# A change to a kernel

A Trainium2 kernel in raw Bass. Each change is traced through the code before it is run; then its result is given, and at the end why.

## The inputs

From the reference program:

~~~python
D_MODEL = 1024
BATCH = 1
SEQ = 512
DEPTH = 1
N_META = 16
D_SSD = D_MODEL
D_CONF = D_MODEL
D_MIX = D_SSD + D_CONF
SSD_HEADDIM = 64
SSD_HEADS = D_SSD // SSD_HEADDIM
SSD_GROUPS = 4
SSD_HPG = SSD_HEADS // SSD_GROUPS
SSD_STATE = 128
SSD_CONV = 4
SSD_CHUNK = 128
D_XBC = D_SSD + 2 * SSD_GROUPS * SSD_STATE
CONF_KERNEL = 31
D_IN = D_SSD + D_XBC + SSD_HEADS + 2 * D_CONF
PEER_HEADS = 8
PEER_NKEYS = 128
PEER_EXPERTS = PEER_NKEYS * PEER_NKEYS
PEER_DKEY = 256
PEER_TOPK = 16
PEER_BLOCK = 256
EPS = 1e-5
HEAD_DIM = 64
N_Q_HEADS = 8
N_KV_HEADS = 2
Q_REP = N_Q_HEADS // N_KV_HEADS
ATTN_WIDTH = N_Q_HEADS * HEAD_DIM
KV_WIDTH = N_KV_HEADS * HEAD_DIM
WINDOW = 128
ATTN_BLOCK = 128
N_GMLP_GROUPS = 8
GMLP_WIDTH = D_MODEL - ATTN_WIDTH
GMLP_GROUP_DIM = GMLP_WIDTH // N_GMLP_GROUPS
CHUNK = 128
MIX_WIDTH = ATTN_WIDTH + GMLP_WIDTH
IN_WIDTH = ATTN_WIDTH + 2 * KV_WIDTH + 2 * GMLP_WIDTH
N_EXPERTS = 32
TOP_K = 4
D_FF = D_MODEL
SWIGLU_LIMIT = 7.0
SWIGLU_ALPHA = 1.702
def setup_inputs(seed=0):
    out = dict(first_inputs(seed))
    for name, value in second_inputs(seed + 1).items():
        if name != "x":
            out[name + "_2"] = value
    return out
def setup_inputs(seed=0):
    import zlib
    import numpy as np
    out = dict(_drawn_inputs(seed))
    spreads = {}
    factors = {'ssd_conv_b': 2.778,
     'ssd_D': 10.657,
     'conf_conv_b': 3.146,
     'conf_ln_g': 2.779,
     'conf_ln_b': 5.152,
     'b_in_2': 3.62,
     'sinks_2': 49.815,
     'ln_v_g_2': 6.527,
     'ln_v_b_2': 24.121,
     'b_spatial_2': 4.153,
     'b_router_2': 4.347,
     'b_gate_2': 8.0,
     'b_up_2': 8.0,
     'b_down_2': 6.364,
     'ln2_b_2': 2.852,
     'ssd_norm_w': 2.751,
     'norm_ffn_w': 2.884,
     'b_out_2': 2.699}
    for name, (base, spread) in spreads.items():
        noise = np.random.default_rng([zlib.crc32(name.encode()), seed]).standard_normal(out[name].shape)
        drawn = base * np.exp(spread * noise) if base else spread * noise
        out[name] = __import__('jax').numpy.asarray(drawn.astype(out[name].dtype))
    for name, factor in factors.items():
        out[name] = (out[name] * factor).astype(out[name].dtype)
    return out
~~~

## The kernel

This version passes the check below. Parts that the changes do not touch are left out, as marked.

~~~python
from contextlib import ExitStack
import concourse.bass as bass
from concourse import mybir
F32 = mybir.dt.float32
F32R = mybir.dt.float32r
I32 = mybir.dt.int32
U32 = mybir.dt.uint32
BF16 = mybir.dt.bfloat16
ACT = mybir.ActivationFunctionType
ALU = mybir.AluOpType
AX = mybir.AxisListType
P = 128
D = 1024
KD = D // P
T = 512
M = T // P
META = 16
TA = T + META
HALF = TA // 2
EPS = 1e-5
D_XBC = 2048
HEADS = 16
GROUPS = 4
XT = KD
# ... lines 25 to 32 left out
def chained(eng, sem, start=0):
    n = [start]
    def step(ins):
        n[0] += 1
        ins.then_inc(sem, 1)
        eng.wait_ge(sem, n[0])
    return step
# ... lines 40 to 50 left out
    def sb(self, name, shape, dt=F32):
        return self.ctx.enter_context(self.nc.sbuf_tensor(f"{self.name}_{name}", shape, dt))
    def ps(self, name, shape, dt=F32):
        return self.ctx.enter_context(self.nc.psum_tensor(f"{self.name}_{name}", shape, dt))
    def sem(self, name):
        self.sems.append(self.nc.alloc_semaphore(f"{self.name}_{name}"))
        return self.sems[-1]
    def block(self):
        return self.nc.Block()
# ... lines 60 to 80 left out
def stage_norm_in(nc, c, a):
    with Stage(nc, "norm") as s:
# ... lines 83 to 86 left out
        root = s.sb("root", [P, M + 1])
# ... lines 88 to 91 left out
        cleared, squared, rooted, scaled = (s.sem(n) for n in ("cleared", "squared", "rooted", "scaled"))
        chain, turned, copied, high, low = (s.sem(n) for n in ("chain", "turned", "copied", "high", "low"))
        def part(i):
            m = (M, *range(M))[i // 2]
            n, at = (P, META + m * P) if m < M else (META, 0)
            return n, slice(4 * (i % 2), 4 * (i % 2) + 4), slice(at, at + n)
        with s.block() as block:
            @block.sync
            def _(sp):
                for m in range(M):
                    sp.dma_start(x[:, m, :], tokens(a["x"][0])[:, m, :]).then_inc(loaded[m], 16)
                sp.dma_start(x[0:META, M, :], a["meta_tokens"]).then_inc(loaded[M], 16)
                sp.dma_start(wn[:], a["norm_mix_w"]).then_inc(wn_in, 16)
            @block.scalar
            def _(act):
# ... lines 107 to 115 left out
                for i in range(2 * (M + 1)):
                    n, ks, cols = part(i)
# ... lines 118 to 120 left out
            def _(dve):
# ... lines 122 to 132 left out
                for i in range(2 * (M + 1) + 1):
# ... lines 134 to 140 left out
                    if i >= 1:
                        n, ks, cols = part(i - 1)
# ... lines 143 to 159 left out
def stage_project(nc, c, a):
# ... lines 161 to 174 left out
    with Stage(nc, "proj") as s:
# ... lines 176 to 198 left out
        ps = s.ps("ps", [P, 8, 512])
        w_in_sem = [s.sem(f"w_in{b}") for b in range(RING)]
        high, low, dt_high, dt_low = (s.sem(n) for n in ("high", "low", "dt_high", "dt_low"))
        consts_in = s.sem("consts_in")
        pair_done = s.sem("pair_done")
        sig, a_out, g_ready, conv_end, tapped, chain = (s.sem(n) for n in ("sig", "a_out", "g_ready", "conv_end", "tapped", "chain"))
# ... lines 205 to 219 left out
        with s.block() as block:
# ... lines 221 to 237 left out
            def _(pool):
                for b in range(4):
                    pool.memset(raw[:, b, 0:CONV - 1], 0.0).then_inc(zeroed, 1)
                pool.wait_ge(dt_high, 1)
                pool.tensor_tensor(wdt_lo[:], wdt[:], wdt_hi[:].bitcast(F32), ALU.subtract).then_inc(dt_low, 1)
            @block.tensor
            def _(pe):
                def project_dt():
                    pe.wait_ge(dt_low, 1)
                    pe.wait_ge(*released(DT_JOB - 4))
                    for m in range(M + 1):
                        n, at = (META, 0) if m == 0 else (P, META + (m - 1) * P)
# ... lines 250 to 279 left out
            def _(act):
# ... lines 281 to 286 left out
                def first_tap(i):
                    act.wait_ge(g_ready, i + 1)
                    act.activation(c.yT[:, KD + i, :], gated[:, i % 2, 0:T], ACT.Identity, scale=taps[:, i, 0:1],
                                   bias=cbias[:, i:i + 1])
# ... lines 291 to 296 left out
                for n in range(JOBS):
# ... lines 298 to 312 left out
                    elif kind == "x":
# ... lines 314 to 317 left out
                        act.activation(acc[:, i % 4, :], raw[:, i % 4, 0:TA], ACT.Identity, scale=xtaps[:, i, 0:1],
                                       bias=xbias[:, i:i + 1]).then_inc(raw_tap, 1)
                    elif kind == "z":
                        act.activation(c.zT[:, i, 0:HALF - META], pair(n)[:, 0, META:HALF], ACT.Silu)
                        act.activation(c.zT[:, i, HALF - META:T], pair(n)[:, 1, :], ACT.Silu).then_inc(z_out, 1)
# ... lines 323 to 336 left out
            def _(dve):
# ... lines 338 to 342 left out
                dve.wait_ge(consts_in, 96)
                def dt_start():
                    dve.wait_ge(dt_done, 1)
                    dtp = ps[:, 7, 0:16 * (M + 1)].rearrange("p (m h) -> p m h", m=M + 1)
                    bias = dtb[:].unsqueeze(1).to_broadcast([P, M, HEADS])
# ... lines 348 to 365 left out
                def low_part(n):
                    dve.wait_ge(high, n + 1)
                    dve.tensor_tensor(w_lo[:, n % RING, :, :], w[n % RING], w_hi[:, n % RING, :, :].bitcast(F32),
                                      ALU.subtract).then_inc(low, 1)
# ... lines 370 to 386 left out
                def long_conv(i, part):
# ... lines 388 to 391 left out
                    for k in range(2 + part * SEG, min(2 + part * SEG + SEG, CK)):
                        out = y if k % 2 == 0 else odd[:]
                        if k % 2 in sums:
                            dve.wait_ge(tapped, sums[k % 2])
# ... lines 396 to 406 left out
                taps_done, sums = [0], {}
                for n in range(RING):
                    low_part(n)
                for i in range(ROUNDS):
                    if i < LAST:
                        gate(i)
                    for part in range(ROUND):
# ... lines 414 to 421 left out
                            dt_start()
                        if i == 2 and part == 1:
                            dt_finish()
# ... lines 425 to 481 stand in the diff
        alog = s.sb("alog", [P, HEADS])
        dsk = s.sb("dsk", [P, KD])
        nw = s.sb("nw", [P, KD])
        acs = s.sb("acs", [P, CH, HEADS])
        keep = s.sb("keep", [P, CH, HEADS])
        dec = s.sb("dec", [P, CH, HEADS])
        xdt = s.sb("xdt", [P, HEADS, 64])
        xw = s.sb("xw", [P, HEADS, 64])
        btok = s.sb("btok", [P, GROUPS, P])
        state = s.sb("state", [P, HEADS, 64])
# ... lines 492 to 512 stand in the diff
            @block.sync
            def _(sp):
# ... lines 515 to 526 stand in the diff
                        pe.wait_ge(s_ok, ch)
                    for h in range(2):
# ... lines 529 to 540 stand in the diff
                    pe.wait_ge(b_taken, ch + 1)
                    for g in range(GROUPS):
                        mm = pe.matmul(X[:, g // 2, (g % 2) * 256:(g % 2) * 256 + 256], btok[0:n, g, :],
                                       xw[0:n, 4 * g:4 * g + 4, :].rearrange("p h d -> p (h d)"), start=True, stop=True)
                    mm.then_inc(st_done, 1)
                def decays(n):
# ... lines 547 to 563 stand in the diff
                for n in range(16):
                    ch, g = n // 4 + 1, n % 4
                    if n + 1 < 16:
                        decays(n + 1)
                    pe.wait_ge(w_ok, n + 1)
                    pe.wait_ge(xdt_ok, ch + 1)
                    pe.wait_ge(s_ok, ch)
                    if n >= 2:
                        pe.wait_ge(y_taken, n - 1)
                    for r in range(4):
                        h = 4 * g + r
                        out = Y[64 * (r % 2):64 * (r % 2) + 64, n % 2, (r // 2) * P:(r // 2) * P + P]
                        pe.matmul(out, xdt[:, h, :], lmat[:, n % 2, r, :], start=True, stop=False)
                        mm = pe.matmul(out, state[:, h, :], cw[:, n % 2, r, :], start=False, stop=True)
                    mm.then_inc(y_done, 1)
# ... lines 579 to 595 stand in the diff
                act.activation(dec[:], dec[:], ACT.Exp).then_inc(w_exp, 1)
# ... lines 597 to 620 stand in the diff
                dve.wait_ge(aneg, 1)
                dve.scalar_tensor_tensor(out=c.dta[:], in0=c.dt[:], scalar=-1.0,
# ... lines 623 to 631 stand in the diff
                    n = cols(ch)[1]
                    for h in range(2):
                        dve.wait_ge(x_turned, 2 * ch + h + 1)
                        ins = dve.tensor_tensor(xdt[0:n, 8 * h:8 * h + 8, :],
                                                X[0:n, h, :].rearrange("p (h d) -> p h d", h=8),
                                                c.dt[0:n, ch, 8 * h:8 * h + 8].unsqueeze(2).to_broadcast([n, 8, 64]), ALU.mult)
                        if h == 0:
                            step(ins)
                    ins.then_inc(xdt_ok, 1)
                    dve.wait_ge(xdt_ok, ch + 1)
                    dve.tensor_tensor(xw[0:n, :, :], xdt[0:n, :, :],
                                      keep[0:n, ch, :].unsqueeze(2).to_broadcast([n, HEADS, 64]), ALU.mult).then_inc(xw_ok, 1)
                def take_state(ch):
                    dve.wait_ge(st_done, ch + 1)
                    new = X[:].rearrange("p b (h d) -> p (b h) d", d=64)
# ... lines 647 to 649 left out
                    step(dve.tensor_tensor(state[:], state[:], dec[:, ch, :].unsqueeze(2).to_broadcast([P, HEADS, 64]),
                                           ALU.mult))
                    dve.tensor_tensor(state[:], state[:], new, ALU.add).then_inc(s_ok, 1)
                def prepare(n):
                    ch, g = n // 4 + 1, n % 4
                    at, _ = cols(ch)
                    dve.wait_ge(r_done, n + 1)
                    if n >= 2:
# ... lines 658 to 674 stand in the diff
                prepare(0)
                for n in range(16):
                    ch, g = n // 4 + 1, n % 4
# ... lines 678 to 683 stand in the diff
                        ins = dve.scalar_tensor_tensor(out=c.yT[:, j, at - META:at - META + P],
                                                       in0=c.xbcT[:, j, at:at + P], scalar=dsk[:, j:j + 1],
                                                       in1=Y[:, n % 2, k * P:k * P + P], op0=ALU.mult, op1=ALU.add)
                    step(ins)
                    y = c.yT[:, 2 * g:2 * g + 2, at - META:at - META + P]
                    dve.tensor_tensor(y, y, c.zT[:, 2 * g:2 * g + 2, at - META:at - META + P],
                                      ALU.mult).then_inc(y_taken, 1)
# ... lines 691 to 704 stand in the diff
        w = s.sb("w", [P, RAW, 2, D])
        w_hi = s.sb("w_hi", [P, RING, 2, D], F32R)
        w_lo = s.sb("w_lo", [P, RING, 2, D], F32R)
        y_hi = s.sb("y_hi", [P, RING, 2, T], F32R)
        y_lo = s.sb("y_lo", [P, RING, 2, T], F32R)
        acc = s.ps("acc", [P, M, 2, 512])
        bb = s.sb("bb", [P, D]) if bias is not None else None
        loaded = [s.sem(f"loaded{b}") for b in range(RAW)]
        res_in, bias_in, used, done, y_high, w_high, y_low, w_low, chain = (s.sem(n) for n in (
            "res_in", "bias_in", "used", "done", "y_high", "w_high", "y_low", "w_low", "chain"))
        pairs = kt // 2
        with s.block() as block:
            @block.sync
            def _(sp):
                for q in range(pairs):
                    if q >= RAW:
                        sp.wait_ge(w_low, q - RAW + 1)
                    sp.dma_start(w[:, q % RAW, :, :], rows(w_dram)[:, 2 * q:2 * q + 2, :]).then_inc(loaded[q % RAW], 16)
                    if q == RAW - 1:
                        if resid is not None:
                            sp.dma_start(c.h[:], tokens(resid)).then_inc(res_in, 16)
                        if bias is not None:
                            sp.dma_start(bb[:], bias.to_broadcast([P, D])).then_inc(bias_in, 16)
            @block.scalar
            def _(act):
                for q in range(pairs):
                    if q >= RING:
                        act.wait_ge(used, q - RING + 1)
                    act.activation(y_hi[:, q % RING, :, :], yT[:, 2 * q:2 * q + 2, :], ACT.Copy).then_inc(y_high, 1)
                    act.wait_ge(loaded[q % RAW], 16 * (q // RAW + 1))
                    act.activation(w_hi[:, q % RING, :, :], w[:, q % RAW, :, :], ACT.Copy).then_inc(w_high, 1)
            @block.tensor
            def _(pe):
                for q in range(pairs):
# ... lines 739 to 741 left out
                    for m in range(M):
                        for n in range(2):
                            out, cols = acc[:, m, n, :], slice(n * 512, n * 512 + 512)
# ... lines 745 to 750 left out
                            if q == pairs - 1:
                                mm.then_inc(done, 1)
# ... lines 753 to 755 left out
            def _(dve):
                step = chained(dve, chain)
                for q in range(pairs):
                    r = q % RING
                    dve.wait_ge(y_high, q + 1)
                    dve.tensor_tensor(y_lo[:, r, :, :], yT[:, 2 * q:2 * q + 2, :], y_hi[:, r, :, :].bitcast(F32),
                                      ALU.subtract).then_inc(y_low, 1)
                    dve.wait_ge(w_high, q + 1)
                    dve.tensor_tensor(w_lo[:, r, :, :], w[:, q % RAW, :, :], w_hi[:, r, :, :].bitcast(F32),
                                      ALU.subtract).then_inc(w_low, 1)
# ... lines 766 to 769 left out
                for m in range(M):
                    for n in range(2):
                        dve.wait_ge(done, 2 * m + n + 1)
# ... lines 773 to 777 left out
def stage_token_norm(nc, c, a, name, dst, dstT=None, centre=False, norm=True, row_w=None, row_b=None, col_w=None,
                     save=None, first=None):
    src = c.h
    with Stage(nc, name) as s:
# ... lines 782 to 789 left out
        (w_in, summed, meaned, centred, squared, var, root, inv, scaled, turned, copied, saved, chain) = (
            s.sem(n) for n in ("w_in", "summed", "meaned", "centred", "squared", "var", "root", "inv", "scaled",
                               "turned", "copied", "saved", "chain"))
        n_w = 16 * sum(v is not None for v in (row_w, row_b, col_w))
        with s.block() as block:
# ... lines 795 to 810 left out
            def _(act):
                if not norm:
                    return
                if centre:
                    for m in range(M):
                        act.activation(junk[:, m % 2, :], src[:, m, :], ACT.Copy, accum_out=stat[:, 0, m:m + 1]).then_inc(summed, 1)
# ... lines 817 to 889 left out
def stage_queries(nc, c, a):
    with Stage(nc, "query") as s:
# ... lines 892 to 898 left out
        def cols(t, n):
            return t[:, :, (n % 4) * P:(n % 4) * P + P]
        with s.block() as block:
            @block.sync
            def _(sp):
                for n in range(NQ // 4):
                    if n >= 2:
                        sp.wait_ge(low, 4 * (n - 1))
                    sp.dma_start(w[:, n % 2, :, :], wq[:, :, n * 512:n * 512 + 512]).then_inc(w_in[n % 2], 16)
# ... lines 908 to 922 left out
            def _(dve):
                for n in range(NQ):
                    dve.wait_ge(high, n + 1)
                    dve.tensor_tensor(cols(w_lo, n), cols(w[:, n // 4 % 2, :, :], n), cols(w_hi, n).bitcast(F32),
                                      ALU.subtract).then_inc(low, 1)
            @block.tensor
            def _(pe):
                for n in range(NQ):
                    pe.wait_ge(low, n + 1)
                    if n >= 4:
                        pe.wait_ge(q_taken, n - 3)
                    for k in range(KD):
                        hi, lo = cols(w_hi, n)[:, k, :], cols(w_lo, n)[:, k, :]
                        pe.matmul(q_ps[:, n % 4, :], hi, c.x_hi[:, k, :], start=(k == 0), stop=False)
                        pe.matmul(q_ps[:, n % 4, :], hi, c.x_lo[:, k, :], start=False, stop=False)
                        mm = pe.matmul(q_ps[:, n % 4, :], lo, c.x_hi[:, k, :], start=False, stop=(k == KD - 1))
                    mm.then_inc(q_done, 1)
# ... lines 940 to 968 left out
        (keys_in, s_done, s_taken, s_used, chain, centred, exped, picks, turned, copied) = (
            s.sem(n) for n in ("keys_in", "s_done", "s_taken", "s_used", "chain", "centred",
                               "exped", "picks", "turned", "copied"))
# ... lines 972 to 992 left out
            def _(pool):
                for t in range(SCORED):
                    pool.wait_ge(wd_h, t + 1)
                    pool.tensor_tensor(tile(wd_lo, t), tile(wd, t), tile(wd_hi, t).bitcast(F32),
                                       ALU.subtract).then_inc(wd_l, 1)
# ... lines 998 to 1136 left out
def stage_gate_matrix(nc, c, a):
    U = 4
    R = 4
# ... lines 1140 to 1143 left out
        ps = s.ps("ps", [P, R, U, NK])
        minus = s.sb("minus", [P, TD])
        far = s.sb("far", [P, 2, NK])
        (weighed, g_done, taken, negated, spread, tented) = (s.sem(n) for n in (
            "weighed", "g_done", "taken", "negated", "spread", "tented"))
# ... lines 1149 to 1177 left out
            def _(pool):
                with pool.Fori(0, BATCHES) as b:
                    for v in range(2):
                        pool.wait_ge(wd_h, b * 2 + (v + 1))
                        pool.wait_ge(gelued, b * 2 + (v + 1))
                        pool.tensor_tensor(wd_lo[:, v, :], wd[:, v, :], wd_hi[:, v, :].bitcast(F32),
                                           ALU.subtract).then_inc(wd_l, 1)
# ... lines 1185 to 1294 left out
def stage_peer_experts(nc, c, a):
    U = 8
# ... lines 1297 to 1313 left out
        Y = s.ps("Y", [P, 6, 512])
# ... lines 1315 to 1555 left out
            def _(act):
                for k in range(KD):
                    act.activation(c.x_hi[:, k, :], c.hT[:, k, :], ACT.Copy).then_inc(high, 1)
            @block.vector
            def _(dve):
                for k in range(KD):
                    dve.wait_ge(high, k + 1)
                    dve.tensor_tensor(c.x_lo[:, k, :], c.hT[:, k, :], c.x_hi[:, k, :].bitcast(F32),
                                      ALU.subtract).then_inc(low, 1)
AH = 8
AJ = 4
GG = 8
# ... lines 1568 to 1587 left out
        sq = s.sb("sq", [P, M, GG, 64])
        stat = s.sb("stat", [P, 2, M, GG])
        ps = s.ps("ps", [P, 8, 512])
# ... lines 1591 to 1734 left out
        X = s.ps("X", [P, 2, 4, P])
# ... lines 1736 to 1745 left out
            def _(sp):
                sp.dma_start(sink[:], a["sinks_2"].to_broadcast([P, AH]).rearrange("p (t j) -> p t j", t=2)).then_inc(sink_in, 16)
                sp.dma_start(wsT[:], a["w_spatial_2T"]).then_inc(ws_in, 16)
                bs = a["b_spatial_2"][0].rearrange("(k two) t -> two k t", two=2)
                for two in range(2):
                    sp.dma_start(bsb[64 * two:64 * two + 64, :, :],
                                 bs[two:two + 1].to_broadcast([64, 4, P])).then_inc(bs_in, 16)
            @block.gpsimd
            def _(pool):
                pool.memset(mask[:], 0.0).then_inc(masked, 1)
                pool.wait_ge(masked, 1)
                pool.affine_select(out=mask[:, 0:P], in_=mask[:, 0:P], compare_op=ALU.is_gt, fill=NEG, base=0,
                                   pattern=[[1, P]], channel_multiplier=-1).then_inc(masked, 1)
                pool.affine_select(out=mask[:, P:W2], in_=mask[:, P:W2], compare_op=ALU.is_ge, fill=NEG, base=0,
                                   pattern=[[-1, P]], channel_multiplier=1).then_inc(masked, 1)
                pool.wait_ge(ws_in, 16)
                pool.affine_select(out=wsT[:], in_=wsT[:], compare_op=ALU.is_ge, fill=0.0, base=0,
                                   pattern=[[0, GG], [1, P]], channel_multiplier=-1).then_inc(ws_ok, 1)
# ... lines 1764 to 1887 left out
CHUNK = 512
# ... lines 1889 to 1905 left out
        tot = s.sb("tot", [P, M])
# ... lines 1907 to 1926 left out
        ps = s.ps("ps", [P, 8, 512])
# ... lines 1928 to 1936 left out
            def _(sp):
                sp.dma_start(wr[:], rows(a["w_router_2"][0])).then_inc(wr_in, 16)
                sp.dma_start(br[:], a["b_router_2"].to_broadcast([P, EXPERTS])).then_inc(br_in, 16)
                sp.dma_start(bd[:], a["b_down_2"][0]).then_inc(bd_in, 16)
                sp.wait_ge(blanked, 2)
                sp.dma_start(table.rearrange("(p r) w -> p r w", p=P), blank[:]).then_inc(blank_out, 16)
                sp.wait_ge(owned, 1)
                e = sp.value_load(c.owner[0:1, 0:1], min_val=0, max_val=EXPERTS - 1)
                for q in range(AHEAD):
                    sp.dma_start(c.raw[q], chunk_source(a, e, q)).then_inc(c.ahead[q], 16)
# ... lines 1947 to 1994 left out
            def _(act):
                act.wait_ge(shifted, 1)
                act.activation(gate[:], gate[:], ACT.Exp).then_inc(exped, 1)
                act.wait_ge(turned, 1)
                act.activation(geT[:], ps[0:EXPERTS, 3, :].rearrange("e (m t) -> e m t", m=M), ACT.Copy).then_inc(gt_ok, 1)
# ... lines 2000 to 2070 left out
def stage_experts(nc, c, a):
# ... lines 2072 to 2076 left out
    with Stage(nc, "moe") as s:
# ... lines 2078 to 2081 left out
        bias = s.sb("bias", [P, 2 * D], F32R)
# ... lines 2083 to 2095 left out
        Y = s.ps("Y", [P, 2, CHUNK])
        X = s.ps("X", [P, 2, 4, P])
# ... lines 2098 to 2117 left out
        with s.block() as block:
# ... lines 2119 to 2174 left out
            def _(pe):
# ... lines 2176 to 2189 left out
                with pe.Fori(0, NBLK // 2) as it:
                    for u in range(2):
                        j = it * 2 + u
                        with pe.If(j < n):
                            pe.wait_ge(x_low, j + 1)
                            pe.wait_ge(picked, j + 1)
                            for p in range(PIECES):
# ... lines 2197 to 2214 left out
                                else:
                                    for f in range(2):
# ... lines 2217 to 2219 left out
                                        for b in range(2):
                                            cols = slice(b * CHUNK, (b + 1) * CHUNK)
# ... lines 2222 to 2231 left out
            def _(act):
# ... lines 2233 to 2257 left out
                with act.Fori(0, NBLK // 2) as it:
                    for u in range(2):
                        j = it * 2 + u
                        with act.If(j < n):
# ... lines 2262 to 2278 left out
                            for b in range(2):
                                ins = act.activation(y[:, u, b * CHUNK:(b + 1) * CHUNK], Y[:, b, :], ACT.Copy,
                                                     scale=slot[:, u, 2:3].bitcast(F32))
# ... lines 2282 to 2346 left out
def stage_combine_norm(nc, c, a, out):
    with Stage(nc, "comb") as s:
# ... lines 2349 to 2353 left out
        rstd = s.sb("rstd", [P, M])
        loaded = [s.sem(f"loaded{m}") for m in range(M)]
        (gain_in, shift_in, chain, folded, ready, summed, centred, squared, var, root, scaled, finished, saved) = (
            s.sem(n) for n in ("gain_in", "shift_in", "chain", "folded", "ready", "summed", "centred", "squared",
                               "var", "root", "scaled", "finished", "saved"))
        src = c.pair_rows.rearrange("(m p k) d -> p m k d", p=P, k=EK)
        with s.block() as block:
            @block.sync
            def _(sp):
                for m in range(M):
                    sp.dma_start(r[:, m, :, :], src[:, m, :, :]).then_inc(loaded[m], 16)
                    if m == 0:
                        sp.dma_start(gain[:], a["ln2_g_2"].to_broadcast([P, D])).then_inc(gain_in, 16)
                        sp.dma_start(shift[:], a["ln2_b_2"].to_broadcast([P, D])).then_inc(shift_in, 16)
                for m in range(M):
                    sp.wait_ge(finished, m + 1)
                    sp.dma_start(tokens(out)[:, m, :], c.h[:, m, :]).then_inc(saved, 16)
                sp.wait_ge(saved, 16 * M)
# ... lines 2372 to 2385 left out
            def _(act):
                for m in range(M):
                    act.wait_ge(ready, m + 1)
                    act.activation(junk[:, 0, :], c.h[:, m, :], ACT.Copy, accum_out=mean[:, m:m + 1]).then_inc(summed, 1)
                    act.wait_ge(centred, m + 1)
                    act.activation(junk[:, 1, :], c.h[:, m, :], ACT.Square, accum_out=rstd[:, m:m + 1]).then_inc(squared, 1)
                    act.wait_ge(var, m + 1)
                    act.activation(rstd[:, m:m + 1], rstd[:, m:m + 1], ACT.Sqrt).then_inc(root, 1)
            @block.vector
            def _(dve):
# ... lines 2396 to 2403 left out
                def centre(m):
                    h = c.h[:, m, :]
                    dve.wait_ge(summed, m + 1)
                    step(dve.tensor_scalar(mean[:, m:m + 1], mean[:, m:m + 1], 1.0 / D, None, ALU.mult))
                    dve.tensor_scalar(h, h, mean[:, m:m + 1], None, ALU.subtract).then_inc(centred, 1)
                def scale(m):
                    h, v = c.h[:, m, :], rstd[:, m:m + 1]
                    dve.wait_ge(squared, m + 1)
                    dve.tensor_scalar(v, v, 1.0 / D, EPS, ALU.mult, ALU.add).then_inc(var, 1)
                    dve.wait_ge(root, m + 1)
                    step(dve.reciprocal(v, v))
                    dve.scalar_tensor_tensor(out=h, in0=h, scalar=v, in1=gain[:], op0=ALU.mult, op1=ALU.mult).then_inc(scaled, 1)
                dve.wait_ge(gain_in, 16)
                for m in range(M):
                    add_rows(m)
                    if m >= 1:
                        scale(m - 1)
                    centre(m)
                scale(M - 1)
def program(nc, a, out):
    with ExitStack() as ctx:
# ... lines 2425 to 2427 left out
        with ExitStack() as mixed:
            c.yT = c.sb(mixed, "yT", [P, 2 * KD, T])
            with ExitStack() as front:
                c.front(front)
                with ExitStack() as tmp:
                    c.u_hi = c.sb(tmp, "u_hi", [P, KD, TA], F32R)
# ... lines 2434 to 2440 stand in the diff
            c.peer(peer)
            with ExitStack() as tmp:
                xn = c.sb(tmp, "xn", [P, M, D])
                stage_token_norm(nc, c, a, "nffn", xn, c.hT, col_w=a["norm_ffn_w"], first=(c.x_first[:], a["norm_ffn_row"]))
# ... lines 2445 to 2456 left out
def second_block(nc, c, a, out):
    with ExitStack() as mix:
# ... lines 2459 to 2461 left out
        stage_out_proj(nc, c, a, "out2", c.mixT, a["w_out_2"], KD, None, ALPHA, bias=a["b_out_2"])
# ... lines 2463 to 2471 left out
        self.ident = self.sb(ctx, "ident", [P, P])
        self.ones = self.sb(ctx, "ones", [P, P])
        self.upper = self.sb(ctx, "upper", [P, P])
        self.count = self.sb(ctx, "count", [P, P])
        self.count_i = self.sb(ctx, "count_i", [P, P], I32)
    def sb(self, ctx, name, shape, dt=F32):
        return ctx.enter_context(self.nc.sbuf_tensor(f"all_{name}", shape, dt))
# ... lines 2479 to 2508 left out
        self.xbcT = self.sb(ctx, "xbcT", [P, 16, TA])
        self.zT = self.sb(ctx, "zT", [P, KD, T])
        self.dt = self.sb(ctx, "dt", [P, M + 1, HEADS])
        self.dta = self.sb(ctx, "dta", [P, M + 1, HEADS])
FRONT = ("x", "meta_tokens", "norm_mix_w", "w_in", "ssd_dt_bias", "conf_taps", "conf_conv_b", "ssd_taps",
         "ssd_conv_b", "ssd_A_log", "ssd_D", "ssd_norm_w", "conf_ln_g", "conf_ln_b")
def layout(inputs):
# ... lines 2516 to 2541 left out
    cols = np.concatenate([heads, np.arange(AH * 64, 1792)])
# ... lines 2543 to 2550 left out
    bias = np.stack([v["b_gate_2"][0], v["b_up_2"][0]], 1)
# ... lines 2552 to 2574 left out
~~~

## The check

Each version is built for the chip and then run in the instruction-level simulator with its race detector on. The run must end, and the outputs must be finite and agree with the reference within bounds. A version can fail by a data race, a semaphore race, a deadlock, NaN or inf, wrong values, a read of memory that it has not written, or a refusal by the build. The simulator fills memory that was never written with NaN and refuses most reads of bytes that still belong to an earlier tile.

## Change 1, to the kernel above

~~~diff
--- before.py
+++ after.py
@@ -425,57 +425,6 @@
                         if i >= 1 and part == 4:
                             short_convs(2 * i - 2)
                 short_convs(2 * ROUNDS - 2)
-def stage_conf_norm(nc, c, a):
-    with Stage(nc, "cnorm") as s:
-        sq = s.sb("sq", [P, KD, T])
-        rstd = s.sb("rstd", [P, T])
-        gam = s.sb("gam", [P, KD])
-        bet = s.sb("bet", [P, KD])
-        tot = s.ps("tot", [P, 2, T])
-        consts_in = s.sem("consts_in")
-        summed, centred, squared, var, root, chain, normed, done = (
-            s.sem(n) for n in ("summed", "centred", "squared", "var", "root", "chain", "normed", "done"))
-        with s.block() as block:
-            @block.sync
-            def _(sp):
-                sp.dma_start(gam[:], a["conf_ln_g"]).then_inc(consts_in, 16)
-                sp.dma_start(bet[:], a["conf_ln_b"]).then_inc(consts_in, 16)
-            @block.tensor
-            def _(pe):
-                for i in range(KD):
-                    mm = pe.matmul(tot[:, 0, :], c.ones[:], c.yT[:, KD + i, :], start=(i == 0), stop=(i == KD - 1))
-                mm.then_inc(summed, 1)
-                for i in range(KD):
-                    pe.wait_ge(squared, i + 1)
-                    mm = pe.matmul(tot[:, 1, :], c.ones[:], sq[:, i, :], start=(i == 0), stop=(i == KD - 1))
-                mm.then_inc(summed, 1)
-            @block.vector
-            def _(dve):
-                step = chained(dve, chain)
-                dve.wait_ge(summed, 1)
-                for i in range(KD):
-                    y = c.yT[:, KD + i, :]
-                    dve.scalar_tensor_tensor(out=y, in0=tot[:, 0, :], scalar=-1.0 / D, in1=y,
-                                             op0=ALU.mult, op1=ALU.add).then_inc(centred, 1)
-                dve.wait_ge(summed, 2)
-                dve.tensor_scalar(rstd[:], tot[:, 1, :], 1.0 / D, EPS, ALU.mult, ALU.add).then_inc(var, 1)
-                dve.wait_ge(root, 1)
-                step(dve.reciprocal(rstd[:], rstd[:]))
-                for i in range(KD):
-                    y = c.yT[:, KD + i, :]
-                    dve.tensor_tensor(y, y, rstd[:], ALU.mult).then_inc(normed, 1)
-            @block.scalar
-            def _(act):
-                for i in range(KD):
-                    act.wait_ge(centred, i + 1)
-                    act.activation(sq[:, i, :], c.yT[:, KD + i, :], ACT.Square).then_inc(squared, 1)
-                act.wait_ge(var, 1)
-                act.activation(rstd[:], rstd[:], ACT.Sqrt).then_inc(root, 1)
-                act.wait_ge(consts_in, 32)
-                for i in range(KD):
-                    act.wait_ge(normed, i + 1)
-                    y = c.yT[:, KD + i, :]
-                    act.activation(y, y, ACT.Silu, scale=gam[:, i:i + 1], bias=bet[:, i:i + 1]).then_inc(done, 1)
 def stage_ssd(nc, c, a):
     CH = M + 1
     with Stage(nc, "ssd") as s:
@@ -492,21 +441,32 @@
         lmat = s.sb("lmat", [P, 2, 4, P])
         cw = s.sb("cw", [P, 2, 4, P])
         cbm = s.sb("cbm", [P, 2, P])
-        sq = s.sb("sq", [P, KD, T])
-        rstd = s.sb("rstd", [P, GROUPS, T])
+        sq = s.sb("sq", [P, 4, 2, P])
+        rstd = s.sb("rstd", [P, M * GROUPS])
+        gam = s.sb("gam", [P, KD])
+        bet = s.sb("bet", [P, KD])
+        csq = s.sb("csq", [P, KD, T])
+        crstd = s.sb("crstd", [P, M])
         X = s.ps("X", [P, 2, 512])
-        A_ = s.ps("A", [P, 512])
         R = s.ps("R", [P, 2, 4, P])
         CB = s.ps("CB", [P, 4, P])
         Y = s.ps("Y", [P, 2, 512])
+        tot = s.ps("tot", [P, 512])
         consts_in = s.sem("consts_in")
         aneg, dta_ok, cs_done, cs_ok, w_exp, chain, dve_w = (
             s.sem(n) for n in ("aneg", "dta_ok", "cs_done", "cs_ok", "w_exp", "chain", "dve_w"))
         x_turned, b_turned, b_taken, xdt_ok, xw_ok = (
             s.sem(n) for n in ("x_turned", "b_turned", "b_taken", "xdt_ok", "xw_ok"))
-        r_done, e_ok, e_exp, q_exp, w_ok = (s.sem(n) for n in ("r_done", "e_ok", "e_exp", "q_exp", "w_ok"))
+        r_done, r_read, e_exp, q_exp, w_ok = (s.sem(n) for n in ("r_done", "r_read", "e_exp", "q_exp", "w_ok"))
         y_done, y_taken, st_done, s_ok = (s.sem(n) for n in ("y_done", "y_taken", "st_done", "s_ok"))
-        squared, sums, var, root = (s.sem(n) for n in ("squared", "sums", "var", "root"))
+        squared, sums, var, root, inv, spread, normed = (
+            s.sem(n) for n in ("squared", "sums", "var", "root", "inv", "spread", "normed"))
+        c_sum, c_centred, c_squared, c_sq_sum, c_var, c_root, c_inv, c_spread, c_normed, c_done = (
+            s.sem(n) for n in ("c_sum", "c_centred", "c_squared", "c_sq_sum", "c_var", "c_root", "c_inv", "c_spread",
+                               "c_normed", "c_done"))
+        c_sums, y_sums = CB[:, 2, 0:M], CB[:, 3, 0:M * GROUPS]
+        cs = CB[:, 0:2, 0:CH * HEADS]
+        wide = [X[:, 0, :], X[:, 1, :], *(R[:, i, :, :].rearrange("p r t -> p (r t)") for i in range(2))]
         def cols(ch):
             return (0, META) if ch == 0 else (META + (ch - 1) * P, P)
         with s.block() as block:
@@ -515,12 +475,17 @@
                 sp.dma_start(alog[:], a["ssd_A_log"].to_broadcast([P, HEADS])).then_inc(consts_in, 16)
                 sp.dma_start(dsk[:], a["ssd_D"]).then_inc(consts_in, 16)
                 sp.dma_start(nw[:], a["ssd_norm_w"]).then_inc(consts_in, 16)
+                sp.dma_start(gam[:], a["conf_ln_g"]).then_inc(consts_in, 16)
+                sp.dma_start(bet[:], a["conf_ln_b"]).then_inc(consts_in, 16)
             @block.tensor
             def _(pe):
+                for i in range(KD):
+                    mm = pe.matmul(tot[:], c.ones[:], c.yT[:, KD + i, :], start=(i == 0), stop=(i == KD - 1))
+                mm.then_inc(c_sum, 1)
                 pe.wait_ge(dta_ok, 1)
                 dta = c.dta[:].rearrange("p c h -> p (c h)")
-                pe.matmul(A_[:, 0:CH * HEADS], c.upper[:], dta, start=True, stop=True)
-                pe.matmul(A_[:, 128:128 + CH * HEADS], c.ones[:], dta, start=True, stop=True).then_inc(cs_done, 1)
+                pe.matmul(cs[:, 0, :], c.upper[:], dta, start=True, stop=True)
+                pe.matmul(cs[:, 1, :], c.ones[:], dta, start=True, stop=True).then_inc(cs_done, 1)
                 def turn(ch):
                     at, n = cols(ch)
                     if ch > 0:
@@ -529,12 +494,6 @@
                         for k in range(4):
                             t = pe.transpose(X[0:n, h, k * P:(k + 1) * P], c.xbcT[:, 4 * h + k, at:at + n], c.ident[:])
                         t.then_inc(x_turned, 1)
-                    if ch == M:
-                        return
-                    pe.wait_ge(cs_ok, 1) if ch == 0 else pe.wait_ge(b_taken, ch)
-                    for g in range(GROUPS):
-                        t = pe.transpose(A_[0:n, g * P:(g + 1) * P], c.xbcT[:, XT + g, at:at + n], c.ident[:])
-                    t.then_inc(b_turned, 1)
                 def new_state(ch):
                     n = cols(ch)[1]
                     pe.wait_ge(xw_ok, ch + 1)
@@ -547,17 +506,41 @@
                     ch, g = n // 4 + 1, n % 4
                     at, _ = cols(ch)
                     if n >= 2:
-                        pe.wait_ge(e_ok, n - 1)
-                        pe.wait_ge(q_exp, n - 1)
-                        pe.wait_ge(w_ok, n - 1)
+                        pe.wait_ge(r_read, n - 1)
                     for r in range(4):
                         pe.matmul(R[:, n % 2, r, :], c.dta[:, ch, 4 * g + r:4 * g + r + 1].to_broadcast([P, P]),
                                   c.upper[:], start=True, stop=True)
-                    if n >= 1:
+                    if n == 0:
+                        pe.wait_ge(cs_ok, 2)
+                    else:
                         pe.wait_ge(dve_w, n)
                     pe.matmul(CB[:, n % 2, :], c.xbcT[:, XT + g, at:at + P], c.xbcT[:, XT + 4 + g, at:at + P],
                               start=True, stop=True).then_inc(r_done, 1)
+                def square_sums(n):
+                    pe.wait_ge(squared, n + 1)
+                    for k in range(2):
+                        mm = pe.matmul(y_sums[:, n:n + 1], sq[:, n % 4, k, :], c.ones[:, 0:1], start=(k == 0), stop=(k == 1))
+                    mm.then_inc(sums, 1)
+                def turn_b(ch):
+                    at, n = cols(ch)
+                    pe.wait_ge(xdt_ok, ch + 1)
+                    for g in range(GROUPS):
+                        t = pe.transpose(X[0:n, 0, g * P:(g + 1) * P], c.xbcT[:, XT + g, at:at + n], c.ident[:])
+                    t.then_inc(b_turned, 1)
+                def conf_square_sums(m):
+                    pe.wait_ge(c_squared, KD)
+                    for i in range(KD):
+                        mm = pe.matmul(c_sums[:, m:m + 1], csq[:, i, m * P:m * P + P], c.ones[:, 0:1],
+                                       start=(i == 0), stop=(i == KD - 1))
+                    mm.then_inc(c_sq_sum, 1)
+                def conf_spread():
+                    pe.wait_ge(c_inv, 1)
+                    for m in range(M):
+                        mm = pe.matmul(tot[:, m * P:m * P + P], crstd[:, m:m + 1].to_broadcast([P, P]), c.ident[:],
+                                       start=True, stop=True)
+                    mm.then_inc(c_spread, 1)
                 turn(0)
+                turn_b(0)
                 new_state(0)
                 turn(1)
                 decays(0)
@@ -579,17 +562,30 @@
                     if g == 3 and ch < M:
                         new_state(ch)
                         turn(ch + 1)
+                    if n % 4 == 1 and ch < M:
+                        turn_b(ch)
+                    if n >= 3:
+                        pe.wait_ge(dve_w, min(n + 2, 16))
+                        if n == 9:
+                            pe.wait_ge(c_var, 1)
+                        square_sums(n - 3)
+                    if 5 <= n < 5 + M:
+                        conf_square_sums(n - 5)
+                    if n == 11:
+                        conf_spread()
+                for n in range(13, 16):
+                    square_sums(n)
+                pe.wait_ge(inv, 1)
+                pe.wait_ge(e_exp, 16)
                 for g in range(GROUPS):
-                    pe.wait_ge(squared, g + 1)
-                    pe.wait_ge(y_taken, 16)
-                    if g >= 2:
-                        pe.wait_ge(var, g - 1)
-                    for k in range(2):
-                        mm = pe.matmul(Y[:, g % 2, :], c.ones[:], sq[:, 2 * g + k, :], start=(k == 0), stop=(k == 1))
-                    mm.then_inc(sums, 1)
+                    for m in range(M):
+                        n = GROUPS * m + g
+                        mm = pe.matmul(wide[g][:, m * P:m * P + P], rstd[:, n:n + 1].to_broadcast([P, P]), c.ident[:],
+                                       start=True, stop=True)
+                    mm.then_inc(spread, 1)
             @block.scalar
             def _(act):
-                act.wait_ge(consts_in, 48)
+                act.wait_ge(consts_in, 80)
                 act.activation(alog[:], alog[:], ACT.Exp).then_inc(aneg, 1)
                 act.wait_ge(cs_ok, 2)
                 act.activation(keep[:], keep[:], ACT.Exp).then_inc(w_exp, 1)
@@ -597,24 +593,49 @@
                 def take_b(ch):
                     n = cols(ch)[1]
                     act.wait_ge(b_turned, ch + 1)
-                    act.activation(btok[0:n, :, :], A_[0:n, :].rearrange("p (g n) -> p g n", g=GROUPS),
+                    act.activation(btok[0:n, :, :], X[0:n, 0, :].rearrange("p (g n) -> p g n", g=GROUPS),
                                    ACT.Copy).then_inc(b_taken, 1)
+                def square(n):
+                    ch, g = n // 4 + 1, n % 4
+                    at = (ch - 1) * P
+                    act.wait_ge(y_taken, n + 1)
+                    if n >= 4:
+                        act.wait_ge(sums, n - 3)
+                    act.activation(sq[:, n % 4, :, :], c.yT[:, 2 * g:2 * g + 2, at:at + P], ACT.Square).then_inc(squared, 1)
+                def conf_square(i):
+                    act.wait_ge(c_centred, i + 1)
+                    act.activation(csq[:, i, :], c.yT[:, KD + i, :], ACT.Square).then_inc(c_squared, 1)
                 take_b(0)
-                take_b(1)
                 for n in range(16):
                     act.wait_ge(r_done, n + 1)
                     if n >= 2:
                         act.wait_ge(y_done, n - 1)
                     act.activation(cw[:, n % 2, :, :], R[:, n % 2, :, :], ACT.Exp).then_inc(q_exp, 1)
-                    act.wait_ge(e_ok, n + 1)
-                    act.activation(lmat[:, n % 2, :, :], lmat[:, n % 2, :, :], ACT.Exp).then_inc(e_exp, 1)
-                    if n % 4 == 0 and 1 < n // 4 + 1 < M:
-                        take_b(n // 4 + 1)
-                for g in range(GROUPS):
-                    act.wait_ge(y_taken, 16)
-                    act.activation(sq[:, 2 * g:2 * g + 2, :], c.yT[:, 2 * g:2 * g + 2, :], ACT.Square).then_inc(squared, 1)
-                act.wait_ge(var, GROUPS)
+                    ch, g = n // 4 + 1, n % 4
+                    for r in range(4):
+                        h = 4 * g + r
+                        ins = act.activation(lmat[:, n % 2, r, :], R[:, n % 2, r, :], ACT.Relu, scale=-1.0, bias=acs[:, ch, h:h + 1])
+                    ins.then_inc(r_read, 1)
+                    act.wait_ge(r_read, n + 1)
+                    act.activation(lmat[:, n % 2, :, :], lmat[:, n % 2, :, :], ACT.Exp, scale=-1.0).then_inc(e_exp, 1)
+                    if n % 4 == 2 and ch < M:
+                        take_b(ch)
+                    if n >= 2:
+                        square(n - 2)
+                    if 1 <= n < 5:
+                        conf_square(2 * n - 2)
+                        conf_square(2 * n - 1)
+                    if n == 10:
+                        act.wait_ge(c_var, 1)
+                        act.activation(crstd[:], crstd[:], ACT.Sqrt).then_inc(c_root, 1)
+                square(14)
+                square(15)
+                act.wait_ge(var, 1)
                 act.activation(rstd[:], rstd[:], ACT.Sqrt).then_inc(root, 1)
+                for i in range(KD):
+                    act.wait_ge(c_normed, i + 1)
+                    y = c.yT[:, KD + i, :]
+                    act.activation(y, y, ACT.Silu, scale=gam[:, i:i + 1], bias=bet[:, i:i + 1]).then_inc(c_done, 1)
             @block.vector
             def _(dve):
                 step = chained(dve, chain)
@@ -623,9 +644,8 @@
                                          in1=alog[:].unsqueeze(1).to_broadcast([P, CH, HEADS]),
                                          op0=ALU.mult, op1=ALU.mult).then_inc(dta_ok, 1)
                 dve.wait_ge(cs_done, 1)
-                n_ = CH * HEADS
-                step(dve.tensor_copy(acs[:].rearrange("p c h -> p (c h)"), A_[:, 0:n_]))
-                step(dve.tensor_copy(dec[:].rearrange("p c h -> p (c h)"), A_[:, 128:128 + n_]))
+                step(dve.tensor_copy(acs[:].rearrange("p c h -> p (c h)"), cs[:, 0, :]))
+                step(dve.tensor_copy(dec[:].rearrange("p c h -> p (c h)"), cs[:, 1, :]))
                 dve.tensor_tensor(keep[:], dec[:], acs[:], ALU.subtract).then_inc(cs_ok, 2)
                 dve.wait_ge(w_exp, 2)
                 def take_x(ch):
@@ -658,17 +678,34 @@
                         dve.wait_ge(y_done, n - 1)
                     dve.tensor_tensor(cbm[:, n % 2, :], CB[:, n % 2, :], c.upper[:], ALU.mult).then_inc(dve_w, 1)
                     dve.wait_ge(q_exp, n + 1)
-                    for r in range(4):
-                        h = 4 * g + r
-                        ins = dve.tensor_scalar(lmat[:, n % 2, r, :], R[:, n % 2, r, :], acs[:, ch, h:h + 1], 0.0,
-                                                ALU.subtract, ALU.min)
-                    ins.then_inc(e_ok, 1)
                     dve.tensor_tensor(cw[:, n % 2, :, :], cw[:, n % 2, :, :],
                                       c.xbcT[:, XT + 4 + g, at:at + P].unsqueeze(1).to_broadcast([P, 4, P]), ALU.mult)
                     dve.wait_ge(e_exp, n + 1)
                     dve.wait_ge(dve_w, n + 1)
                     dve.tensor_tensor(lmat[:, n % 2, :, :], lmat[:, n % 2, :, :],
                                       cbm[:, n % 2, :].unsqueeze(1).to_broadcast([P, 4, P]), ALU.mult).then_inc(w_ok, 1)
+                def conf_centre(i):
+                    y = c.yT[:, KD + i, :]
+                    dve.wait_ge(c_sum, 1)
+                    dve.scalar_tensor_tensor(out=y, in0=tot[:], scalar=-1.0 / D, in1=y,
+                                             op0=ALU.mult, op1=ALU.add).then_inc(c_centred, 1)
+                def conf_scale(i):
+                    y = c.yT[:, KD + i, :]
+                    dve.wait_ge(c_spread, 1)
+                    dve.tensor_tensor(y, y, tot[:], ALU.mult).then_inc(c_normed, 1)
+                def conf_work(n):
+                    if n < 4:
+                        conf_centre(2 * n)
+                        conf_centre(2 * n + 1)
+                    if n == 9:
+                        dve.wait_ge(c_sq_sum, M)
+                        dve.tensor_scalar(crstd[:], c_sums, 1.0 / D, EPS, ALU.mult, ALU.add).then_inc(c_var, 1)
+                    if n == 11:
+                        dve.wait_ge(c_root, 1)
+                        dve.reciprocal(crstd[:], crstd[:]).then_inc(c_inv, 1)
+                    if n >= 12:
+                        conf_scale(2 * n - 24)
+                        conf_scale(2 * n - 23)
                 take_x(0)
                 take_state(0)
                 take_x(1)
@@ -678,6 +715,7 @@
                     at, _ = cols(ch)
                     if n + 1 < 16:
                         prepare(n + 1)
+                    conf_work(n)
                     dve.wait_ge(y_done, n + 1)
                     for k in range(2):
                         j = 2 * g + k
@@ -691,14 +729,14 @@
                     if g == 3 and ch < M:
                         take_state(ch)
                         take_x(ch + 1)
-                for g in range(GROUPS):
-                    dve.wait_ge(sums, g + 1)
-                    dve.tensor_scalar(rstd[:, g, :], Y[:, g % 2, :], 1.0 / 256, EPS, ALU.mult, ALU.add).then_inc(var, 1)
+                dve.wait_ge(sums, 16)
+                dve.tensor_scalar(rstd[:], y_sums, 1.0 / 256, EPS, ALU.mult, ALU.add).then_inc(var, 1)
                 dve.wait_ge(root, 1)
-                step(dve.reciprocal(rstd[:], rstd[:]))
+                dve.reciprocal(rstd[:], rstd[:]).then_inc(inv, 1)
                 for j in range(KD):
+                    dve.wait_ge(spread, j // 2 + 1)
                     dve.scalar_tensor_tensor(out=c.yT[:, j, :], in0=c.yT[:, j, :], scalar=nw[:, j:j + 1],
-                                             in1=rstd[:, j // 2, :], op0=ALU.mult, op1=ALU.mult).then_inc(chain, 1)
+                                             in1=wide[j // 2], op0=ALU.mult, op1=ALU.mult).then_inc(normed, 1)
 def stage_out_proj(nc, c, a, name, yT, w_dram, kt, resid, resid_scale, bias=None):
     RAW, RING = 4, 3
     with Stage(nc, name) as s:
@@ -2434,7 +2472,6 @@
                     c.u_lo = c.sb(tmp, "u_lo", [P, KD, TA], F32R)
                     stage_norm_in(nc, c, a)
                     stage_project(nc, c, a)
-                stage_conf_norm(nc, c, a)
                 stage_ssd(nc, c, a)
             stage_out_proj(nc, c, a, "out1", c.yT, a["w_out"][0], 2 * KD, a["x"][0], 1.0)
         with ExitStack() as peer:
~~~

### Trace

1. The diff, hunk by hunk:
 - `stage_conf_norm` and its call are deleted.
 - `stage_ssd` buffers: `sq` becomes [P,4,2,P] and `rstd` becomes [P,16]. New are `gam`, `bet`, `csq`, `crstd` and PSUM `tot`; `A_` goes. New semaphores arrive, and `e_ok` gives way to `r_read`. The views `c_sums`, `y_sums` and `cs` lie in `CB`; `wide` lies in `X` and `R`.
 - Sync: two more DMAs on `consts_in`.
 - PE: conf sums into `tot`, `cs` in `CB`, B transposes moved to `X` bank 0, new waits in `decays`, column sums, spreads.
 - ACT: `take_b` reads `X`; Relu replaces the DVE subtract/min; `square`, `conf_square` and the late Silu are added.
 - DVE: reads `cs`, loses its R read, gains `conf_work` and a new tail.

2. Space. PSUM: X 2 banks, R 2 (4·128·4 = 2048 bytes each), CB 1, Y 2, tot 1, which makes 8. SBUF: old `sq` 16 KiB plus `rstd` 8 KiB; new `sq` 4 KiB, `csq` 16 KiB and under 1 KiB of small tiles. The stage shrinks. It creates 39 semaphores, against the 256 on the core, of which some are reserved. The release code in `Stage` is left out.

3. Constants. Five DMAs add 80 and ACT does `act.wait_ge(consts_in, 80)`. DVE's `dsk` and `nw` reads follow `aneg`, which follows that wait. `gam` and `bet` are read by ACT only. Closed.

4. `cs`. PE writes `CB[:,0,0:80]` and `CB[:,1,0:80]`, then `cs_done`. DVE copies both with `step`, and `keep` adds 2 to `cs_ok`. Could `decays(0)` overwrite CB early? It does `pe.wait_ge(cs_ok, 2)` before the CB matmul. ACT's new read of `acs` as bias also follows its own wait for `cs_ok` 2, and the copy into `acs` was waited on through `chain`.

5. X bank 0 shared by x, B and state. ch 0: `turn(0)` gives x_turned 2; DVE reads both halves, xdt_ok 1; `turn_b(0)` waits `xdt_ok` 1; ACT reads, b_taken 1; `new_state(0)` waits `b_taken` 1; `turn(1)` waits `s_ok` 1. ch 1: `turn_b(1)` at PE n=1 waits xdt_ok 2, `take_b(1)` at ACT n=2 waits b_turned 2, `new_state(1)` at n=3 waits b_taken 2. ch 3: n=9, n=10, n=11. The `xw` product reads only SBUF. For `btok` reuse, `take_b(2)` needs b_turned 3, issued after `new_state(1)` on PE. The Trainium skill's TensorE page says MATMULs start and complete in program order, so those reads are over.

6. R and the decay arithmetic. The old form is exp(min(R−acs, 0)); the new form is Relu(acs−R), then Exp with scale −1, the same value. Is `r_read` alone enough where three waits stood? In the decay loop R's readers are now only ACT: the `cw` Exp and four Relus, with the increment on the last Relu. The Trainium skill's PSUM page calls ScalarE's queue strict FIFO. `decays(n)` waits `r_read` n−1, covering n−2's reads of bank n%2. `lmat[n%2]` is rewritten by ACT after `y_done` n−1, so PE's read and DVE's earlier product are over. The in-place Exp waits `r_read` n+1 on its own engine. DVE waits `e_exp` n+1.

7. CB bank collisions, since CB now carries extra columns. At PE n=3 the code waits `dve_w` 5, which is `prepare(4)`'s read; `prepare(5)` cannot read until `r_done` 6, issued by `decays(5)` in PE n=4, after `square_sums(0)`. At n=8, dve_w 10 comes before `square_sums(5)` and `conf_square_sums(3)`. At n=14 and 15 the wait is 16 and no `prepare` remains. The `c_sums` read is in DVE `conf_work(9)`, after `prepare(10)` and so after `decays(10)`. PE's next CB write is `square_sums(6)`, behind `pe.wait_ge(c_var, 1)` at n=9. The y_sums read waits `sums` 16, after which PE never writes CB.

8. Does `start=True` in one bank spoil stored sums? Each group (2 or 8 matmuls) is issued without another between, and the PSUM page says `first_mm` clears bits, not data. Columns already finished keep their numbers. The later matmuls of a group find their own bits set.

9. Shapes and maths. `square_sums` has lhsT `sq[:, n%4, k, :]` [128,128] and rhs ones [128,1], so out is [128,1] per token. Column n = 4(ch−1)+g matches `GROUPS * m + g`. The divisor 256 is two tiles. `conf_square_sums(m)` adds eight tiles, and `conf_work(9)` divides by 1024. The spread has rstd column as stationary operand times ident, giving out[i,j] = rstd[j]. `wide[j//2]` is the group of tile j. Each DVE instruction takes one PSUM tensor input. All writes are fp32.

10. Conf data. `c_sum` follows PE's reads of yT's upper half; centring at DVE n=0..3 covers tiles 0..7. `conf_square` at ACT n=1..4 covers 0..7. `c_squared` 8 is needed at PE n=5. `c_sq_sum` reaches 4 at n=8. `tot` is rewritten only after `c_inv`, and scaling at n=12..15 covers 0..7. ACT's Silu waits `c_normed` i+1. The DVE rewrite of yT is ordered behind its own centring through c_centred, c_squared, c_sq_sum, c_var and onward to c_spread.

11. Deadlock, early trip. ACT n=1 waits c_centred 2 from `conf_work(0)`, after `prepare(1)`, which needs e_exp 2, already issued by ACT. PE n=3: `turn(2)` needs s_ok 2, where DVE n=3 needs y_done 4 and st_done 2, both issued earlier. `square_sums(0)` needs squared 1 from ACT n=2, which needs y_taken 1.

12. Deadlock, n=9..11. PE n=9 stops for c_var. DVE first needs e_exp 11 from ACT n=10, which needs r_done 11 (issued) and y_done 9. ACT places its c_var wait after that Exp, and its `take_b(3)` needs b_turned 4, issued at PE n=9 ahead of the c_var wait. DVE n=11 needs c_root from ACT n=10, then gives c_inv, takes y_done 12 and does `take_state(3)`; PE `turn(4)` then proceeds, followed by `conf_spread`. `prepare(12)` needs e_exp 13 from ACT n=12; ACT n=11's `square(9)` needs y_taken 10 and sums 6, from PE n=8. No cycle.

13. `sq` ring. `square(4)` waits `sums` 1, which is `square_sums(0)`; `square(15)` waits 12, which is `square_sums(11)` at PE n=14. The tail on PE does 13, 14 and 15 after ACT's last squares; total 16.

14. Tail. `wide` reuses X, last read by `take_x(4)` (xdt_ok 5, waited by PE at n=12), and R, last read before `e_exp` 16, which PE waits on. PE fills bank g+1 while DVE reads bank g, so no bank is shared. DVE's overwrite of yT follows sums 16, hence all squares.

15. Weighing. No fault was found. The riskiest access is the shared CB bank, with `y_sums` and `c_sums` beside DVE's CB read; `pe.wait_ge(dve_w, min(n + 2, 16))` and the c_var wait at n=9 close it. Residual risk lies in the left-out `Stage` code and the one-column fp32 matmuls. The forecast is a pass.

Verdict before the run: it passes the check (chance of passing: 88 in 100).

### Result

The version passed the check. It also gave the right result on a Trainium2 chip.

## Why change 1 passed

A near version produced NaN or inf:

~~~text
NonfiniteError: dt.float32@ssd_R_set+384:[[1024, 128], [1, 128]]_acted has 696 nonfinite elements, 4.248046875%
~~~

From that version to this one (the hunks that bear on the fault; 12 others are left out):

~~~diff
--- before.py
+++ after.py
@@ -432,5 +432,5 @@
         dsk = s.sb("dsk", [P, KD])
         nw = s.sb("nw", [P, KD])
-        nacs = s.sb("nacs", [P, CH, HEADS])
+        acs = s.sb("acs", [P, CH, HEADS])
         keep = s.sb("keep", [P, CH, HEADS])
         dec = s.sb("dec", [P, CH, HEADS])
@@ -608,8 +615,10 @@
                     for r in range(4):
                         h = 4 * g + r
-                        ins = act.activation(lmat[:, n % 2, r, :], R[:, n % 2, r, :], ACT.Exp, bias=nacs[:, ch, h:h + 1])
-                    ins.then_inc(e_exp, 1)
-                    if n % 4 == 0 and 1 < n // 4 + 1 < M:
-                        take_b(n // 4 + 1)
+                        ins = act.activation(lmat[:, n % 2, r, :], R[:, n % 2, r, :], ACT.Relu, scale=-1.0, bias=acs[:, ch, h:h + 1])
+                    ins.then_inc(r_read, 1)
+                    act.wait_ge(r_read, n + 1)
+                    act.activation(lmat[:, n % 2, :, :], lmat[:, n % 2, :, :], ACT.Exp, scale=-1.0).then_inc(e_exp, 1)
+                    if n % 4 == 2 and ch < M:
+                        take_b(ch)
                     if n >= 2:
                         square(n - 2)
@@ -636,8 +645,7 @@
                                          op0=ALU.mult, op1=ALU.mult).then_inc(dta_ok, 1)
                 dve.wait_ge(cs_done, 1)
-                n_ = CH * HEADS
-                step(dve.tensor_scalar(nacs[:].rearrange("p c h -> p (c h)"), A_[:, 0:n_], -1.0, None, ALU.mult))
-                step(dve.tensor_copy(dec[:].rearrange("p c h -> p (c h)"), A_[:, 128:128 + n_]))
-                dve.tensor_tensor(keep[:], dec[:], nacs[:], ALU.add).then_inc(cs_ok, 2)
+                step(dve.tensor_copy(acs[:].rearrange("p c h -> p (c h)"), cs[:, 0, :]))
+                step(dve.tensor_copy(dec[:].rearrange("p c h -> p (c h)"), cs[:, 1, :]))
+                dve.tensor_tensor(keep[:], dec[:], acs[:], ALU.subtract).then_inc(cs_ok, 2)
                 dve.wait_ge(w_exp, 2)
                 def take_x(ch):
@@ -675,7 +683,6 @@
                     dve.wait_ge(e_exp, n + 1)
                     dve.wait_ge(dve_w, n + 1)
-                    l = lmat[:, n % 2, :, :]
-                    dve.scalar_tensor_tensor(out=l, in0=l, scalar=1.0, in1=cbm[:, n % 2, :].unsqueeze(1).to_broadcast([P, 4, P]),
-                                             op0=ALU.min, op1=ALU.mult).then_inc(w_ok, 1)
+                    dve.tensor_tensor(lmat[:, n % 2, :, :], lmat[:, n % 2, :, :],
+                                      cbm[:, n % 2, :].unsqueeze(1).to_broadcast([P, 4, P]), ALU.mult).then_inc(w_ok, 1)
                 def conf_centre(i):
                     y = c.yT[:, KD + i, :]
~~~

The easiest place to break was the decay, now built on ScalarE. `R` holds the cumulative `dta` of the column token, and `acs` that of the row token. `dta` is never positive as long as `c.dt`, whose lines are left out, is never negative, because alog is exponentiated and the product is multiplied by -1. Above zero difference means a masked pair: `R` minus `acs` is positive there and can be large. The kernel before the change clamped with `ALU.min` against 0.0 ahead of Exp. The passing version computes `ACT.Relu, scale=-1.0, bias=acs[:, ch, h:h + 1]`, then `ACT.Exp, scale=-1.0`, so the exponent is at most 0 and the result at most 1.

The near version ran `ACT.Exp, bias=nacs[:, ch, h:h + 1]` straight on `R`. Its message names the activation of `ssd_R_set+384`, 128 columns wide: slot 0, r = 3, 696 of 16384 elements, 4.248%. Exp overflowed, and `op0=ALU.min` with 1.0 came only afterwards, on DVE. The rule comes from the code and the message: clamp before Exp, since the simulator rejects a nonfinite intermediate. That the later min and the mask would have given finite outputs on a chip is likely, not run.

The trace in hindsight. Step 6 decided it: Relu(acs−R), then Exp with scale −1, equals the old exp(min(R−acs, 0)). It did not say that an unclamped Exp overflows in the masked triangle. Steps 2 and 15 rested partly on left-out `Stage` code. The pass settles that doubt for the build and the simulator, and the doubt over one-column fp32 matmuls; the correct chip run agrees. Steps 7, 12 and 14 recount correctly: `dve_w` 5 at n=3, c_var ahead of `square_sums(6)`, and `e_exp` 16 ahead of the writes to `wide`.

To carry over. When the clamp of a masked decay's exponent moves to another engine, check that the exponent is still clamped before Exp, since a min or mask afterwards leaves a nonfinite intermediate that the checker rejects.
